# A change to a kernel

A Trainium2 kernel in raw Bass. Each change is traced through the code before it is run; then its result is given, and at the end why.

## The inputs

From the reference program:

~~~python
D_MODEL = 1024
BATCH = 1
SEQ = 2048
DEPTH = 1
DEC_BATCH = 8
DEC_SEQ = 1
PAST_LEN = 8192
PAGE_SIZE = 128
MIX_WIDTH = D_MODEL
ATT_WIDTH = MIX_WIDTH // 2
SSM_WIDTH = MIX_WIDTH - ATT_WIDTH
HEAD_DIM = 64
N_ATT_HEADS = ATT_WIDTH // HEAD_DIM
SSM_GROUP_CH = 16
N_SSM_GROUPS = SSM_WIDTH // SSM_GROUP_CH
SSM_STATE = 64
IN_WIDTH = 3 * ATT_WIDTH + SSM_WIDTH
D_FF = 2816
CONV_W = 3
Q_BLOCK = 128
RMS_EPS = 1e-6
DT_MIN = 1e-3
DT_MAX = 1e-1
SB_BIAS_INIT = -6.0
kernel_name = "hymba_stickbreak_s5_convffn_step"
~~~

The reference program's inputs, by name, type and shape:

~~~text
x_prompt: float32 [1, 2048, 1024]
x_sample: float32 [8, 1, 1024]
cache_k: float32 [1, 640, 128, 8, 64]
cache_v: float32 [1, 640, 128, 8, 64]
state_ssm_re: float32 [1, 8, 32, 64]
state_ssm_im: float32 [1, 8, 32, 64]
state_ffn_conv: float32 [1, 8, 2, 2816]
page_table: int32 [8, 64]
g_pre_mix: float32 [1, 1024]
w_in: float32 [1, 1024, 2048]
sb_bias: float32 [1, 8]
g_att_out: float32 [1, 512]
lam_re: float32 [1, 32, 64]
lam_im: float32 [1, 32, 64]
log_dt: float32 [1, 32]
b_re: float32 [1, 32, 64, 16]
b_im: float32 [1, 32, 64, 16]
c_re: float32 [1, 32, 16, 64]
c_im: float32 [1, 32, 16, 64]
d_skip: float32 [1, 32, 16]
w_glu: float32 [1, 512, 512]
g_ssm_out: float32 [1, 512]
w_out: float32 [1, 1024, 1024]
g_post_mix: float32 [1, 1024]
g_pre_ffn: float32 [1, 1024]
w_gate: float32 [1, 1024, 2816]
w_up: float32 [1, 1024, 2816]
conv_w: float32 [1, 3, 2816]
conv_b: float32 [1, 2816]
w_down: float32 [1, 2816, 1024]
g_post_ffn: float32 [1, 1024]
~~~

## The kernel

This version passes the check below. Parts that the changes do not touch are left out, as marked.

~~~python
import math
from contextlib import ExitStack
import concourse.bass as bass
from concourse import mybir
F32 = mybir.dt.float32
F32R = mybir.dt.float32r
I32 = mybir.dt.int32
ALU = mybir.AluOpType
ACT = mybir.ActivationFunctionType
AX = mybir.AxisListType
P = 128
D = 1024
KD = D // P
T = 2048
NS = 8
NT = T + NS
H, HD = 8, 64
AW = H * HD
QT = AW // P
G, GC, NP = 32, 16, 64
PAIRS = G // 2
L = 8
NC = T // L
FF = 2816
FT = FF // P
# ... lines 26 to 31 stand in the diff
GELU_SET = 11
class Stage:
# ... lines 34 to 40 left out
    def sb(self, name, shape, dt=F32):
        return self.ctx.enter_context(self.nc.sbuf_tensor(f"{self.name}_{name}", shape, dt))
# ... lines 43 to 46 left out
    def sem(self, name):
        self.signals.append(self.nc.alloc_semaphore(name=f"{self.name}_{name}"))
        return self.signals[-1]
    def sems(self, name, n):
        return [self.sem(f"{name}{i}") for i in range(n)]
# ... lines 52 to 63 left out
def project_qku(nc, A, keep, xh, xl):
    with ExitStack() as ctx:
# ... lines 66 to 69 left out
        ktok, kstok = work[:, 0:T].rearrange("p (n c) -> p n c", c=P), work[0:NS, T:T + P]
        k_sb = m.sb("k_sb", [P, NT])
        junk = k_sb[:, 2 * CH:2 * CH + D]
# ... lines 73 to 75 left out
        xg = m.sb("xg", [P, 2, KD, P])
        w = {x: m.sb(f"w{x}", [P, KD, P]) for x in "qku"}
# ... lines 78 to 84 stand in the diff
        normed, turned, gained, x_hi, x_lo = (m.sem(n) for n in ("normed", "turned", "gained", "x_hi", "x_lo"))
        w_hi, w_lo = ({x: m.sem(f"w{x}_{part}") for x in "qku"} for part in ("hi", "lo"))
        w_loaded = {x: m.sem(f"w{x}_loaded") for x in "qku"}
        w_used = m.sem("w_used")
# ... lines 89 to 101 stand in the diff
        def first_evac(x, r):
# ... lines 103 to 108 stand in the diff
                def load_x(t):
                    s, n, _ = place(t)
                    if t >= XS:
                        sp.wait_ge(turned, t - XS + 1)
                    src = x_p[t] if t < LASTX else A["x_sample"].rearrange("b o d -> (b o) d")
# ... lines 114 to 126 left out
                def store_k(i):
                    sp.wait_ge(k_copied, (i + 1) * 5)
                    sp.dma_start(A["k_prompt"][0, 0].rearrange("(n p) h d -> p n (h d)", p=P)[:, :, bass.ds(i * P, P)],
                                 ktok).then_inc(ktok_stored, 16)
                    sp.dma_start(A["k_sample"][0, :, 0].rearrange("b h d -> b (h d)")[:, bass.ds(i * P, P)],
                                 kstok).then_inc(ktok_stored, 16)
# ... lines 133 to 138 stand in the diff
                sp.wait_ge(ktok_stored, 32 * QT)
                for done in (q_stored, k_stored, u_stored):
                    sp.wait_ge(done, 16 * QT)
            @block.gpsimd
            def _(pool):
                pool.memset(ident[:], 0.0).then_inc(consts, 1)
                pool.memset(mhalf[:], -0.5).then_inc(consts, 1)
                pool.memset(eps[:], EPS).then_inc(consts, 1)
                pool.wait_ge(consts, 3)
                pool.affine_select(out=ident[:], in_=ident[:], compare_op=ALU.not_equal, fill=1.0, base=0,
                                   pattern=[[-1, P]], channel_multiplier=1).then_inc(consts, 1)
                for t in range(LASTX + 1):
                    s, n, _ = place(t)
# ... lines 152 to 157 stand in the diff
                    s, n, _ = place(t)
                    act.wait_ge(x_loaded[s], 16 * (t // XS + 1))
                    act.wait_ge(squared, t)
                    act.activation(junk[0:n, :], xt[0:n, s, :], ACT.Square, scale=D ** -0.5,
                                   accum_out=ss[0:n, s, :]).then_inc(squared, 1)
                def high(t):
                    _, n, cols = place(t)
                    act.wait_ge(gained, t + 1)
                    act.activation(xh[:, :, cols], xg[:, t % 2, :, 0:n], ACT.Copy).then_inc(x_hi, 1)
                def split(x, i):
                    act.wait_ge(w_loaded[x], i * 16 + 16)
                    act.activation(wh[x][:], w[x][:], ACT.Copy).then_inc(w_hi[x], 1)
                def first_copy(x, r):
                    o, n = chunk(r)
                    first = r % 2 if r < NCH else T_BANK
                    act.wait_ge(chunk_ready, first_evac(x, r))
                    if x == "q":
                        act.activation(qu_sb[:, o:o + n], bank[:, first, 0:n], ACT.Copy, scale=HD ** -0.5).then_inc(qk_evac, 1)
                    else:
                        if r == 2:
# ... lines 178 to 183 stand in the diff
                for t in range(LASTX + 1):
                    if t + 3 <= LASTX:
# ... lines 186 to 192 left out
                    if s == 1 and r >= 2:
                        first_copy("k", r - 2)
# ... lines 195 to 203 stand in the diff
                        act.wait_ge(chunk_ready, i * 15 + first + tc + 1)
                        act.activation(sb[:, o:o + n], bank[:, tc, 0:n], ACT.Copy, scale=scale).then_inc(qk_evac, 1)
                    act.wait_ge(qk_evac, i * 10 + first + PER)
# ... lines 207 to 209 left out
                def column_tile(i, last, copied):
                    act.wait_ge(u_stored, i * 16)
                    if copied:
                        act.wait_ge(qk_evac, 2 * PER)
# ... lines 214 to 219 left out
                    act.wait_ge(k_turned, i * 5)
                    if copied:
                        store(k_sb, i, k_stored, A["kT"])
                    else:
                        out_copy("k", k_sb, i, PER, k_stored, A["kT"], 1.0)
# ... lines 225 to 230 stand in the diff
                        act.wait_ge(w_used, i * 3 + 3)
                        split("u", i + 1)
                column_tile(0, False, True)
                with act.Fori(1, QT - 1) as i:
                    column_tile(i, False, False)
                column_tile(QT - 1, True, False)
            @block.vector
            def _(dve):
# ... lines 239 to 242 left out
                def gain(t):
                    _, n, _ = place(t)
                    dve.wait_ge(turned, t + 1)
                    if t >= 2:
                        dve.wait_ge(x_lo, t - 1)
# ... lines 248 to 251 left out
                def low(t):
                    _, n, cols = place(t)
                    dve.wait_ge(x_hi, t + 1)
                    dve.tensor_tensor(xl[:, :, cols], xg[:, t % 2, :, 0:n], xh[:, :, cols].bitcast(F32), ALU.subtract
                                      ).then_inc(x_lo, 1)
                def split(x, i):
                    dve.wait_ge(w_hi[x], i + 1)
# ... lines 259 to 264 stand in the diff
                        norm(t + 2)
# ... lines 266 to 270 left out
                low(LASTX)
                u3 = qu_sb[:, 0:T].rearrange("p (t k) -> p t k", t=L)
                def column_tile(i, last):
# ... lines 274 to 277 left out
                    for tc in range(PER):
                        o, n = chunk(tc)
                        dve.wait_ge(chunk_ready, i * 15 + 2 * PER + tc + 1)
                        if tc < NCH:
                            dve.tensor_copy(u3[:, :, tc * (CH // L):(tc + 1) * (CH // L)],
# ... lines 283 to 295 stand in the diff
                with dve.Fori(1, QT - 1) as i:
                    column_tile(i, False)
                column_tile(QT - 1, True)
            @block.tensor
            def _(pe):
                pe.wait_ge(consts, 4)
# ... lines 302 to 311 left out
                def part(x, tc, out, ks):
                    o, n = chunk(tc)
                    for k in ks:
                        for z, (a, t) in enumerate(((wh, xh), (wh, xl), (wl, xh))):
                            last = pe.matmul(out[:, 0:n], a[x][:, k, :], t[:, k, o:o + n],
                                             start=(k == 0 and z == 0), stop=(k == KD - 1 and z == 2))
# ... lines 318 to 331 stand in the diff
                    for s in range(XS):
                        t = XS * (r + 1) + s
                        if t <= LASTX:
                            turn(t)
                        x = "qk"[s // 2]
                        first = r % 2 + (K_BANK if x == "k" else 0)
                        if s % 2 == 0:
                            pe.wait_ge(x_lo, XS * (r + 1))
                            pe.wait_ge(w_lo[x], 1)
                            if r >= 2:
                                pe.wait_ge(qk_evac, first_evac(x, r - 2))
                            part(x, r, bank[:, first, :], range(HALF))
# ... lines 344 to 373 stand in the diff
    b_raw = m.far("b_raw", [P, 2, PAIRS, GC])
# ... lines 375 to 391 left out
    return dict(m=m, raw=raw, c_raw=c_raw, ldt=ldt, b_raw=b_raw, cT=cT, dT=dT, lam=lam, sm=sm, e_base=e_base, ang=ang, cnt=cnt, sc=sc, rho8=rho8, pw=pw, pwd=pwd, bb=bb, CL=CL, tmp=tmp, turn_by=turn_by)
def project_v(nc, A, keep, xh, xl, pre):
    with ExitStack() as ctx:
# ... lines 395 to 398 left out
        v_bank = m.ps("bank", [P, 4, AW])
        bank = m.ps("bank_pre", [P, 3, CH])
        ident = keep["ident"]
# ... lines 402 to 603 left out
        ident = keep["ident"]
# ... lines 605 to 625 left out
        bank = m.ps("bank2", [P, 8, CH])
# ... lines 627 to 905 left out
PP = 2
# ... lines 907 to 913 left out
def stage_attention(nc, A, keep):
# ... lines 915 to 925 left out
    with ExitStack() as ctx:
        m = Stage(nc, ctx, "att")
        ident = keep["ident"]
        NX, NW, NZ = 4, 4, 5
# ... lines 930 to 934 left out
        X = m.sb("X", [P, NX, CH])
        Wt = m.sb("Wt", [P, NW, CH])
        S = m.sb("S", [P, 2, CH])
# ... lines 938 to 944 left out
        one = m.sb("one", [P, 1])
# ... lines 946 to 954 left out
        R = m.sb("R", [P, H, NPG + 1])
# ... lines 956 to 958 left out
        bank = m.ps("bank3", [P, 8, CH])
        O_B, S_B = NZ, 7
        row_loaded, waited = m.sem("row_loaded"), m.sem("waited")
        table_loaded, table_ready = m.sem("table_loaded"), m.sem("table_ready")
        loaded, consts, wide_set = m.sem("loaded3"), m.sem("consts3"), m.sem("wide_set")
# ... lines 964 to 984 left out
        VG = 2 * PP
        QUAD = P // VG
# ... lines 987 to 1014 left out
        with nc.Block() as block:
# ... lines 1016 to 1327 left out
            def _(pe):
# ... lines 1329 to 1360 left out
                def round_(b, steps, first, last_head, rest):
                    for s in steps:
                        if not rest:
# ... lines 1364 to 1372 left out
                            for q, (key, part) in enumerate(((khl, qhh), (kh1, qlb))):
                                mm = pe.matmul(bank[:, s % NZ, o:], key[:, j * P:(j + 1) * P], part[:, c * CH + o:(c + 1) * CH],
                                               start=(q == 0), stop=(q == 1))
                                if q == 0 and diag(s):
                                    pe.matmul(bank[:, s % NZ, o:o + P], ident[:], fillm[:], start=False, stop=False,
                                              skip_group_check=True)
                            mm.then_inc(z_ready, 1)
                        r, u = behind(b, s, LAG, first, rest)
                        if u is not None:
# ... lines 1382 to 1384 left out
                            last = pe.matmul(bank[:, u % NZ, o:], negtri[:], X[:, u % NX, o:], start=False, stop=True,
                                             skip_group_check=True)
                            o2 = o + P if diag(u) else o
                            if o2 < CH:
                                pe.wait_ge(s_part, r * SUMS[-1] + SUMS[u - 1])
                                last = pe.matmul(bank[:, u % NZ, o2:], negones[:], S[:, (u - 1) % 2, o2:], start=False, stop=True,
                                                 skip_group_check=True)
# ... lines 1392 to 1426 left out
def stage_mix(nc, A, keep):
    with ExitStack() as outer:
        mo = Stage(nc, outer, "mix")
        ident, mhalf, eps = keep["ident"], keep["mhalf"], keep["eps"]
        bank = mo.ps("bank", [P, 8, CH])
        woh, wol = mo.sb("woh", [P, KD, D], F32R), mo.sb("wol", [P, KD, D], F32R)
        gm = mo.sb("gm", [P, KD])
        with ExitStack() as ctx:
            m = Stage(nc, ctx, "glu")
            ssT = m.sb("ssT", [P, QT, NT])
            zT = m.sb("zT", [P, QT, NT])
            zh, zl = (m.sb(n, [P, 2, QT, CH], F32R) for n in ("zh", "zl"))
# ... lines 1439 to 1445 stand in the diff
            glu_ready, gate_ready, ss_ready = (m.sem(n) for n in ("glu_ready", "gate_ready", "ss_ready"))
            def chunk(tc):
                return (tc * CH, CH) if tc < NCH else (T, NS)
# ... lines 1449 to 1456 stand in the diff
                    with nc.allow_non_contiguous_dma(reason="gains per partition"):
                        for j, x in enumerate(("g_att_out", "g_ssm_out")):
                            sp.dma_start(gm[:, j * QT:(j + 1) * QT], A[x].rearrange("o (k p) -> p (o k)", p=P)).then_inc(gm_loaded, 16)
                    for k in range(KD):
# ... lines 1461 to 1476 stand in the diff
                            for k in range(QT):
                                for q, (w, z) in enumerate(((wgh, zh), (wgh, zl), (wgl, zh))):
                                    last = pe.matmul(bank[:, i % 4, 0:n], w[:, k, co * P:(co + 1) * P], z[:, tc % 2, k, 0:n],
                                                     start=(k == 0 and q == 0), stop=(k == QT - 1 and q == 2))
                            last.then_inc(glu_ready, 1)
                            i += 1
                @block.scalar
                def _(act):
                    def z_high(tc):
                        o, n = chunk(tc)
                        act.wait_ge(z_loaded[tc], 16)
# ... lines 1488 to 1496 stand in the diff
                        if tc < NCH:
                            z_high(tc + 1)
                        for co in range(QT):
                            act.wait_ge(glu_ready, i + 1)
                            if i >= 2:
                                act.wait_ge(ss_ready, i - 1)
                            act.activation(half[:, i % 2, 0:n], bank[:, i % 4, 0:n], ACT.Sigmoid).then_inc(gate_ready, 1)
                            if tc < NCH and co % 2 == 1:
                                k = i // 2
                                act.wait_ge(wo_scaled, k + 1)
                                act.activation(woh[:, k, :], wo[:, k % 2, :], ACT.Copy).then_inc(wo_hi, 1)
                            i += 1
                @block.vector
# ... lines 1510 to 1521 stand in the diff
                        if tc < NCH:
                            z_low(tc + 1)
                        for co in range(QT):
                            if tc < NCH and co % 2 == 0:
                                k = i // 2
                                dve.wait_ge(gm_loaded, 32)
                                dve.wait_ge(wo_loaded[k % 2], 16 * (k // 2 + 1))
# ... lines 1529 to 1543 left out
        with ExitStack() as ctx:
# ... lines 1545 to 1549 left out
            sq = m.sb("sq", [P, KD, P])
# ... lines 1551 to 1553 left out
            xt = m.sb("xt", [P, 2, KD, P])
            one = m.sb("one", [P, 1])
# ... lines 1556 to 1561 stand in the diff
            y_ready, y_squared, y_scaled = m.sem("y_ready"), m.sem("y_squared"), m.sem("y_scaled")
            x1_ready, x1_squared, xn_ready, turned = m.sem("x1_ready"), m.sem("x1_squared"), m.sem("xn_ready"), m.sem("turned")
            xt_ready = m.sem("xt_ready")
            waited = m.sem("waited")
            x1_stored, xt_stored, one_set = m.sems("x1_stored", 2), m.sems("xt_stored", 2), m.sem("one_set")
            def rows(t):
                return NS if isinstance(t, int) and t == NTL - 1 else P
# ... lines 1569 to 1578 left out
            def before(t, n):
                return not isinstance(t, int) or t < n
            with nc.Block() as block:
# ... lines 1582 to 1621 left out
                def _(pool):
                    pool.memset(one[:], 1.0).then_inc(one_set, 1)
                    def norm(t, s, ready, summed, out, mean, width, done):
                        n = rows(t)
                        v = st[0:n, s]
                        pool.wait_ge(ready, t + 1)
                        pool.tensor_tensor(v[:, out:out + width], v[:, mean:mean + width],
                                           eps[0:n, :].to_broadcast([n, width]), ALU.add).then_inc(summed, 1)
# ... lines 1630 to 1638 stand in the diff
                    tiles(pool, tile)
                @block.scalar
                def _(act):
                    def prepare(t, s):
                        n = rows(t)
# ... lines 1644 to 1646 left out
                        act.activation(sq[:, :, 0:n], mix[:, s, :, 0:n], ACT.Square, scale=AW ** -0.5).then_inc(squared, 1)
# ... lines 1648 to 1719 left out
                    gain(NTL - 1, 0)
                @block.tensor
# ... lines 1722 to 1733 stand in the diff
                        pe.wait_ge(xn_ready, t + 1)
                        if at_least(t, 1):
                            pe.wait_ge(xt_ready, t)
                        for j in range(KD):
                            last = pe.transpose(bank[:, 4 + j // 4, (j % 4) * P:(j % 4) * P + n], xn[0:n, j * P:(j + 1) * P],
# ... lines 1739 to 1745 stand in the diff
                        for j in range(2):
                            if at_least(t, 1):
                                pe.wait_ge(y_ready if j else half_y, t * 2)
                            for c in range(2):
                                for k in range(j * QT, (j + 1) * QT):
                                    for q, (x, w) in enumerate(((mixh, woh), (mixh, wol), (mixl, woh))):
# ... lines 1752 to 1757 stand in the diff
                            turn(t - 1)
                    tiles(pe, tile)
                    turn(NTL - 1)
# ... lines 1761 to 1774 stand in the diff
        xf = stage[:, 2 * KD * P:].rearrange("p (z n) -> p z n", z=2)
        xh, xl = m.sb("xh", [P, KD, CH], F32R), m.sb("xl", [P, KD, CH], F32R)
        wh, wl = m.sb("wh", [P, 2, KD, P], F32R), m.sb("wl", [P, 2, KD, P], F32R)
        wdf = m.sb("wdf", [P, 2, D])
        wdh, wdl = m.sb("wdh", [P, 2, D], F32R), m.sb("wdl", [P, 2, D], F32R)
# ... lines 1780 to 1786 stand in the diff
        small = m.sb("small", [P, 2, NS])
        prm = m.sb("prm", [P, FT, ROWS])
        tails = m.sb("tails", [P, FT, CW - 1 + NS])
        sums = m.sb("sums", [P, 3, D])
        gpost = m.sb("gpost", [P, D])
        st = m.sb("st", [P, TB + 1, 2])
        bank = m.ps("bank", [P, 8, CH])
        G_B, U_B, SD_B, TL_B, S_B = 0, 2, 4, 5, 6
        S_G, S_U = 2 * P, 2 * P + NS
        x1 = (sums[:, 0, :], sums[:, 1, :], wdf[:, 0, :], wdf[:, 1, :])
        fy = (sums[:, 2, :], conv[:].rearrange("p c n -> p (c n)"), sums[:, 2, :], sums[:, 2, :])
        x_slot = (xf[:, 0, :], xf[:, 1, :], wdf[:, 0, 0:CH], wdf[:, 1, 0:CH])
        rows = sums[0:ROWS].rearrange("p k n -> p (k n)")[:, 0:FF]
        last_gates = sums[0:CW - 1 + NS].rearrange("p k n -> p (k n)")[:, 0:FF]
        y_s = gbuf[0:NS, :, CW - 1:]
# ... lines 1802 to 1809 stand in the diff
        wd_hi, wd_lo, wd_used = m.sem("wd_hi"), m.sem("wd_lo"), m.sem("wd_used")
# ... lines 1811 to 1813 left out
        s_made, s_copied, s_ready = m.sem("s_made"), m.sem("s_copied"), m.sem("s_ready")
        s_saved, s_tapped, s_gelu, s_h = m.sem("s_saved"), m.sem("s_tapped"), m.sem("s_gelu"), m.sem("s_h")
        sd_loaded, sd_used, sd_upper, sd_summed, sd_placed = (
            m.sems("sd_loaded", 2), m.sem("sd_used"), m.sem("sd_upper"), m.sem("sd_summed"), m.sem("sd_placed"))
        s_squared, s_mean, s_r, s_scaled, s_y, s_x1, s_stored = (
            m.sem(n) for n in ("s_squared", "s_mean", "s_r", "s_scaled", "s_y", "s_x1", "s_stored"))
        down_ready, squared, mean_ready, r_ready = (m.sem(n) for n in ("down_ready", "squared", "mean_ready", "r_ready"))
        scaled, y_ready, x1_loaded, y_stored = (m.sems(n, TB) for n in ("scaled", "y_ready", "x1_loaded", "y_stored"))
        tails_turned, tails_copied, conv_stored = m.sem("tails_turned"), m.sem("tails_copied"), m.sem("conv_stored")
        waited = m.sem("waited")
# ... lines 1824 to 1845 left out
        with nc.Block() as block:
# ... lines 1847 to 1989 left out
            def _(pe):
# ... lines 1991 to 1994 left out
                def one_block(b, last):
                    def channels(j, f):
# ... lines 1997 to 2002 left out
                        for k in range(KD):
                            if f == 0 and j == 0:
                                pe.wait_ge(x_lo, b * KD + k + 1)
                            for n, (w, x) in enumerate(((wh, xh), (wh, xl), (wl, xh))):
                                mm = pe.matmul(bank[:, first + f % 2, :], w[:, j, k, :], x[:, k, :],
                                               start=(k == 0 and n == 0), stop=(k == KD - 1 and n == 2))
                        mm.then_inc(done, 1)
                    def sample_channels(f):
# ... lines 2011 to 2014 left out
                        if f < 2:
                            pe.wait_ge(scaled[3], b)
                            pe.wait_ge(xs_loaded, 16)
                        else:
                            pe.wait_ge(s_h, f - 1)
                        for j in range(2) if f == 0 else (None,):
                            cols = slice(0, 2 * P) if j is None else slice(j * P, (j + 1) * P)
                            for k in range(KD):
                                q = k % GRP
                                mm = pe.matmul(bank[q * QUAD:(q + 1) * QUAD, S_B + f % 2, cols], xs[:, k, :],
                                               wf[:, :, k, :] if j is None else w0_s[j][:, k, :],
                                               start=(k < GRP), stop=(k >= KD - GRP), skip_group_check=True)
# ... lines 2027 to 2034 stand in the diff
                        mm.then_inc(s_ready, 1)
                    def sample_down(f):
                        if f == 0:
                            pe.wait_ge(scaled[2], b)
                            pe.wait_ge(hs_zeroed, 1)
# ... lines 2040 to 2042 left out
                        for p in range(2):
                            w = wdf[:, p, :] if f < FT - 2 else stage[:, p * D:(p + 1) * D]
                            for c in range(2):
                                q = 2 * p + c
                                mm = pe.matmul(bank[q * QUAD:(q + 1) * QUAD, SD_B, :], hs[:, f + p, :], w[:, c * CH:(c + 1) * CH],
                                               start=(f == 0), stop=(f == FT - 2), skip_group_check=True)
                        mm.then_inc(sd_used, 2)
                    def turn_tails(c):
# ... lines 2051 to 2057 left out
                        for f in range(GRP * c, end):
                            mm = pe.transpose(bank[0:CW - 1 + NS, TL_B, (f % GRP) * P:(f % GRP + 1) * P], tails[:, f, :], ident[:])
# ... lines 2060 to 2072 left out
                    for f in range(FT):
# ... lines 2074 to 2079 left out
                        for t in order:
# ... lines 2081 to 2096 left out
                            for n, (x, w) in enumerate(((hh, wdh), (hh, wdl), (hl, wdh))):
                                for c in range(2):
                                    mm = pe.matmul(bank[:, 2 * t + c, :], x[:, f, cols], w[:, sl, c * CH:(c + 1) * CH],
# ... lines 2100 to 2194 left out
            def _(dve):
                ts, tt, stt = dve.tensor_scalar, dve.tensor_tensor, dve.scalar_tensor_tensor
                def split(j, n):
                    dve.wait_ge(w_hi[j], n + 1)
                    tt(wl[:, j], wf[:, j], wh[:, j].bitcast(F32), ALU.subtract).then_inc(w_lo[j], 1)
                def split_down(b, f):
                    dve.wait_ge(wd_hi, b * FT + f + 1)
                    tt(wdl[:, f % 2, :], wdf[:, f % 2, :], wdh[:, f % 2, :].bitcast(F32), ALU.subtract).then_inc(wd_lo, 1)
                def split_x(b, k):
                    slot = k % 4 if isinstance(b, int) and b == 0 else k % 2
                    dve.wait_ge(x_hi, b * KD + k + 1)
                    tt(xl[:, k, :], x_slot[slot], xh[:, k, :].bitcast(F32), ALU.subtract).then_inc(x_lo, 1)
                split(0, 0)
# ... lines 2208 to 2214 stand in the diff
                dve.wait_ge(tails_zeroed, 1)
                dve.wait_ge(hs_zeroed, 1)
                dve.wait_ge(g_loaded, 16)
                def one_block(b, last):
                    def taps(f, s, g, end):
                        at = bass.ds(f + s, 1)
                        one = lambda x: x[:, at].rearrange("p o n -> p (o n)")
# ... lines 2222 to 2303 left out
def hybrid_layer(nc, A):
    for name, shape in (("qT", [AW, NT]), ("kT", [AW, NT]), ("uT", [AW, NT]), ("zT", [AW, NT]), ("attT", [AW, NT]),
                        ("ssT", [AW, NT]), ("x1", [NT, D]), ("xnT", [D, NT])):
# ... lines 2307 to 2313 stand in the diff
        stage_attention(nc, A, keep)
        stage_mix(nc, A, keep)
        stage_ffn(nc, A, keep)
_INS = ("x_prompt", "x_sample", "cache_k", "cache_v", "state_ssm_re", "state_ssm_im", "state_ffn_conv", "page_table",
        "g_pre_mix", "w_in", "sb_bias", "g_att_out", "lam_re", "lam_im", "log_dt", "b_re", "b_im", "c_re", "c_im", "d_skip",
        "w_glu", "g_ssm_out", "w_out", "g_post_mix", "g_pre_ffn", "w_gate", "w_up", "conv_w", "conv_b", "w_down", "g_post_ffn")
_OUTS = (("y_prompt", (1, T, D)), ("y_sample", (NS, 1, D)),
# ... lines 2321 to 2330 left out
    arrays, A = {}, {}
# ... lines 2332 to 2334 left out
        A[name] = nc.dram_tensor(f"in_{name}_dram", a.shape, mybir.dt.from_np(a.dtype), kind="ExternalInput").ap()
    for name, shape in _OUTS:
        A[name] = nc.dram_tensor(f"out_{name}_dram", shape, F32, kind="ExternalOutput").ap()
# ... lines 2338 to 2340 left out
~~~

## The check

Each version is built for the chip and then run in the instruction-level simulator with its race detector on. The run must end, and the outputs must be finite and agree with the reference within bounds. A version can fail by a data race, a semaphore race, a deadlock, NaN or inf, wrong values, a read of memory that it has not written, or a refusal by the build. The simulator fills memory that was never written with NaN and refuses most reads of bytes that still belong to an earlier tile.

## Change 1, to the kernel above

~~~diff
--- before.py
+++ after.py
@@ -26,6 +26,8 @@
 PAGE = 128
 NPG = 64
 CH = 512
+GRP = 4
+QUAD = P // GRP
 NCH = T // CH
 EPS = 1e-6
 EXP_LN_SET = 6
@@ -78,7 +80,8 @@
         wh, wl = ({x: m.sb(f"w{x}{part}", [P, KD, P], F32R) for x in "qku"} for part in ("h", "l"))
         qu_sb = m.sb("qu_sb", [P, NT])
         bank = m.ps("bank", [P, 8, CH])
-        ident, mhalf, eps = keep["ident"], keep["mhalf"], keep["eps"]
+        s_rows = m.sb("s_rows", [P, 2, P])
+        ident, mhalf, eps, sel = keep["ident"], keep["mhalf"], keep["eps"], keep["sel"]
         x_loaded = m.sems("x_loaded", XS)
         g_loaded = m.sem("g_loaded")
         squared, rms_steps, rms_ready = m.sem("squared"), m.sem("rms_steps"), m.sem("rms_ready")
@@ -89,13 +92,15 @@
         chunk_ready, qk_evac, u_evac = m.sem("chunk_ready"), m.sem("qk_evac"), m.sem("u_evac")
         q_stored, k_stored, u_stored = m.sem("q_stored"), m.sem("k_stored"), m.sem("u_stored")
         k_turned, k_copied, ktok_stored = m.sem("k_turned"), m.sem("k_copied"), m.sem("ktok_stored")
-        consts = m.sem("consts")
+        consts, waited = m.sem("consts"), m.sem("waited")
+        sel_set, s_padded, s_made, s_copied = (m.sem(n) for n in ("sel_set", "s_padded", "s_made", "s_copied"))
         w_in = A["w_in"][0].rearrange("(k p) c -> p k c", p=P)
         w_col = {"q": 0, "k": AW, "u": 3 * AW}
         x_p = A["x_prompt"][0].rearrange("(n p) d -> n p d", p=P)
         LASTX = T // P
         PER = 5
-        K_BANK, T_BANK = 2, 4
+        xs = xg[:, LASTX % 2, :, 0:QUAD]
+        K_BANK, T_BANK, S_BANK = 2, 4, 7
         HALF = KD // 2
         def place(t):
             return (t % XS, P, slice(t * P, (t + 1) * P)) if t < LASTX else (t % XS, NS, slice(T, NT))
@@ -103,6 +108,8 @@
             return (2 * r if r < NCH else 2 * NCH) + (1 if x == "q" else 2)
         def chunk(tc):
             return (tc * CH, CH) if tc < NCH else (T, NS)
+        def sample_cols(n):
+            return slice((n + 1) * P, (n + 2) * P)
         with nc.Block() as block:
             @block.sync
             def _(sp):
@@ -133,6 +140,8 @@
                 with sp.Fori(0, QT - 1) as i:
                     for n, x in enumerate("qku"):
                         sp.wait_ge(w_lo[x], i + 1)
+                        sp.nop().then_inc(waited, 1)
+                        sp.wait_ge(s_made, i * 3 + n + 1)
                         sp.dma_start(w[x][:], w_in[:, :, bass.ds((i + 1) * P + w_col[x], P)]).then_inc(w_loaded[x], 16)
                     store_k(i)
                 store_k(QT - 1)
@@ -152,6 +161,8 @@
                     pool.wait_ge(squared, t + 1)
                     rsqrt_mean(pool, rms_steps, t, rms[0:n, s, :], ss[0:n, s, :], eps[0:n, :], mhalf[0:n, :]
                                ).then_inc(rms_ready, 1)
+                pool.wait_ge(x_lo, LASTX - 1)
+                pool.memset(xg[:, LASTX % 2, :, NS:QUAD], 0.0).then_inc(s_padded, 1)
             @block.scalar
             def _(act):
                 def square(t):
@@ -178,6 +189,9 @@
                             act.wait_ge(squared, LASTX + 1)
                         second = K_BANK + first if r < NCH else T_BANK + 1
                         act.activation(k_sb[:, o:o + n], bank[:, second, 0:n], ACT.Copy).then_inc(qk_evac, 1)
+                def sample_copy(i, n, after=0):
+                    act.wait_ge(s_made, i * 3 + n + 1 + after)
+                    act.activation(s_rows[:, n % 2, :], bank[:, S_BANK, sample_cols(n)], ACT.Copy).then_inc(s_copied, 1)
                 act.wait_ge(consts, 4)
                 for t in range(3):
                     square(t)
@@ -195,9 +209,12 @@
                 first_copy("k", 2)
                 first_copy("q", 3)
                 first_copy("k", 3)
+                sample_copy(0, 0, 1)
+                sample_copy(0, 1)
                 first_copy("q", NCH)
                 first_copy("k", NCH)
                 def out_copy(x, sb, i, first, stored, dram, scale):
+                    sample_copy(i, first // PER)
                     act.wait_ge(stored, i * 16)
                     for tc in range(PER):
                         o, n = chunk(tc)
@@ -225,6 +242,7 @@
                     if not last:
                         act.wait_ge(w_used, i * 3 + 2)
                         split("k", i + 1)
+                    sample_copy(i, 2)
                     act.wait_ge(u_evac, (i + 1) * PER)
                     act.dma_start(A["uT"][bass.ds(i * P, P), :], qu_sb[:]).then_inc(u_stored, 16)
                     if not last:
@@ -259,6 +277,8 @@
                     dve.tensor_tensor(wl[x][:], w[x][:], wh[x][:].bitcast(F32), ALU.subtract).then_inc(w_lo[x], 1)
                 norm(0)
                 norm(1)
+                dve.wait_ge(consts, 4)
+                dve.tensor_reduce(sel[:], ident[:].rearrange("p (g c) -> p c g", g=GRP)[:, 0:NS, :], AX.X, ALU.add).then_inc(sel_set, 1)
                 dve.wait_ge(g_loaded, 16)
                 for t in range(LASTX + 1):
                     if t + 2 <= LASTX:
@@ -283,13 +303,15 @@
                                             bank[:, tc, :].rearrange("p (k t) -> p t k", t=L)).then_inc(u_evac, 1)
                         else:
                             dve.tensor_copy(qu_sb[:, o:o + n], bank[:, tc, 0:n]).then_inc(u_evac, 1)
-                    dve.wait_ge(ktok_stored, i * 32)
-                    for b in range(4):
-                        dve.wait_ge(k_turned, i * 5 + b + 1)
-                        dve.tensor_copy(ktok[:, 4 * b:4 * b + 4, :],
-                                        bank[:, 5 + b % 2, :].rearrange("p (n c) -> p n c", c=P)).then_inc(k_copied, 1)
-                    dve.wait_ge(k_turned, i * 5 + 5)
-                    dve.tensor_copy(kstok, bank[0:NS, 7, 0:P]).then_inc(k_copied, 1)
+                        if tc == 0:
+                            dve.wait_ge(ktok_stored, i * 32)
+                        for b in range(2 * tc, 2 * tc + 2) if tc < 2 else ():
+                            dve.wait_ge(k_turned, i * 5 + b + 1)
+                            dve.tensor_copy(ktok[:, 4 * b:4 * b + 4, :],
+                                            bank[:, 5 + b % 2, :].rearrange("p (n c) -> p n c", c=P)).then_inc(k_copied, 1)
+                        if tc == 1:
+                            dve.wait_ge(k_turned, i * 5 + 5)
+                            dve.tensor_copy(kstok, bank[0:NS, 7, 0:P]).then_inc(k_copied, 1)
                     if not last:
                         split("u", i + 1)
                 column_tile(0, False)
@@ -318,14 +340,27 @@
                     return last
                 def product(x, tc, out):
                     part(x, tc, out, range(KD)).then_inc(chunk_ready, 1)
-                def turn_keys(i):
-                    for b in range(4):
+                def sample_part(x, n):
+                    for k in range(KD):
+                        q = k % GRP
+                        mm = pe.matmul(bank[q * QUAD:(q + 1) * QUAD, S_BANK, sample_cols(n)], xs[:, k, :], w[x][:, k, :],
+                                       start=(k < GRP), stop=(k >= KD - GRP), skip_group_check=True)
+                    mm.then_inc(s_made, 1)
+                def sample_sum(i, n, out):
+                    pe.wait_ge(s_copied, i * 3 + n + 1)
+                    pe.matmul(out[:, 0:NS], s_rows[:, n % 2, :], sel[:], start=True, stop=True).then_inc(chunk_ready, 1)
+                def turn_keys(i, part):
+                    if part == 0:
+                        pe.wait_ge(qk_evac, i * 10 + 2 * PER)
+                    for b in range(2 * part, 2 * part + 2):
                         pe.wait_ge(k_copied, i * 5 if b < 2 else i * 5 + b - 1)
                         for j in range(4):
                             last = pe.transpose(bank[:, 5 + b % 2, j * P:(j + 1) * P],
                                                 k_sb[:, (4 * b + j) * P:(4 * b + j + 1) * P], ident[:])
                         last.then_inc(k_turned, 1)
-                    pe.transpose(bank[0:NS, 7, 0:P], k_sb[:, T:NT], ident[:]).then_inc(k_turned, 1)
+                    if part == 1:
+                        pe.wait_ge(s_copied, i * 3 + 3)
+                        pe.transpose(bank[0:NS, 7, 0:P], k_sb[:, T:NT], ident[:]).then_inc(k_turned, 1)
                 for t in range(XS):
                     turn(t)
                 for r in range(NCH):
@@ -344,30 +379,45 @@
                         else:
                             part(x, r, bank[:, first, :], range(HALF, KD)).then_inc(chunk_ready, 1)
                 pe.wait_ge(x_lo, LASTX + 1)
+                pe.wait_ge(s_padded, 1)
+                pe.wait_ge(sel_set, 1)
                 for n, x in enumerate("qk"):
-                    product(x, NCH, bank[:, T_BANK + n, :])
+                    sample_part(x, n)
+                for n, x in enumerate("qk"):
+                    sample_sum(0, n, bank[:, T_BANK + n, :])
                     pe.wait_ge(chunk_ready, 2 * NCH + n + 1)
                     pe.nop().then_inc(w_used, 1)
                 pe.wait_ge(w_lo["u"], 1)
+                sample_part("u", 2)
                 for tc in range(PER):
                     pe.wait_ge(qk_evac, first_evac("q", NCH) if tc == NCH else first_evac("k", tc) if tc >= K_BANK else first_evac("q", tc + 2))
-                    product("u", tc, bank[:, tc, :])
+                    if tc == NCH:
+                        sample_sum(0, 2, bank[:, tc, :])
+                    else:
+                        product("u", tc, bank[:, tc, :])
+                    if tc < 2:
+                        turn_keys(0, tc)
                 pe.wait_ge(chunk_ready, 3 * PER)
                 pe.nop().then_inc(w_used, 1)
-                pe.wait_ge(qk_evac, 2 * PER)
-                turn_keys(0)
                 with pe.Fori(1, QT) as i:
                     for n, x in enumerate("qku"):
                         pe.wait_ge(w_lo[x], i + 1)
+                        if n == 0:
+                            pe.wait_ge(k_copied, i * 5)
+                        sample_part(x, n)
                         for tc in range(PER):
                             if n == 0:
                                 pe.wait_ge(u_evac, i * PER)
                             else:
                                 pe.wait_ge(qk_evac, i * 10 + (n - 1) * PER + tc + 1)
-                            product(x, tc, bank[:, tc, :])
+                            if tc == NCH:
+                                sample_sum(i, n, bank[:, tc, :])
+                            else:
+                                product(x, tc, bank[:, tc, :])
+                            if n == 2 and tc < 2:
+                                turn_keys(i, tc)
                         pe.wait_ge(chunk_ready, i * 15 + (n + 1) * PER)
                         pe.nop().then_inc(w_used, 1)
-                    turn_keys(i)
 def ssm_tables(nc, ctx):
     m = Stage(nc, ctx, "pre")
     ldt = m.far("ldt", [PAIRS, 2])
@@ -1439,7 +1489,8 @@
             wo = m.sb("wo", [P, 2, D])
             wg, wgh, wgl = m.sb("wg", [P, QT, AW]), m.sb("wgh", [P, QT, AW], F32R), m.sb("wgl", [P, QT, AW], F32R)
             half = m.sb("half", [P, 2, CH])
-            z_loaded, wg_loaded, wo_loaded = m.sems("z_loaded", NCH + 1), m.sem("wg_loaded"), m.sems("wo_loaded", 2)
+            z_loaded, wg_loaded, wo_loaded = m.sems("z_loaded", NCH + 1), m.sems("wg_loaded", QT), m.sems("wo_loaded", 2)
+            z0_loaded, z0_hi, z0_lo = m.sems("z0_loaded", QT), m.sem("z0_hi"), m.sem("z0_lo")
             gm_loaded = m.sem("gm_loaded")
             ss_stored, wg_hi, wg_lo, z_hi, z_lo = (m.sem(n) for n in ("ss_stored", "wg_hi", "wg_lo", "z_hi", "z_lo"))
             wo_scaled, wo_hi, wo_lo = m.sem("wo_scaled"), m.sem("wo_hi"), m.sem("wo_lo")
@@ -1449,8 +1500,10 @@
             with nc.Block() as block:
                 @block.sync
                 def _(sp):
-                    sp.dma_start(wg[:], A["w_glu"][0].rearrange("(k p) c -> p k c", p=P)).then_inc(wg_loaded, 16)
-                    for tc in range(NCH + 1):
+                    for k in range(QT):
+                        sp.dma_start(wg[:, k, :], A["w_glu"][0, k * P:(k + 1) * P, :]).then_inc(wg_loaded[k], 16)
+                        sp.dma_start(zT[:, k, 0:CH], A["zT"][k * P:(k + 1) * P, 0:CH]).then_inc(z0_loaded[k], 16)
+                    for tc in range(1, NCH + 1):
                         o, n = chunk(tc)
                         sp.dma_start(zT[:, :, o:o + n], A["zT"].rearrange("(k p) n -> p k n", p=P)[:, :, o:o + n]
                                      ).then_inc(z_loaded[tc], 16)
@@ -1461,16 +1514,27 @@
                         if k >= 2:
                             sp.wait_ge(wo_lo, k - 1)
                         sp.dma_start(wo[:, k % 2, :], A["w_out"][0, k * P:(k + 1) * P, :]).then_inc(wo_loaded[k % 2], 16)
+                    for co in range(QT):
+                        sp.wait_ge(ss_ready, QT * (NCH - 1) + co + 1)
+                        sp.dma_start(A["ssT"][co * P:(co + 1) * P, 0:T], ssT[:, co, 0:T]).then_inc(ss_stored, 16)
                     sp.wait_ge(ss_ready, QT * (NCH + 1))
-                    sp.dma_start(A["ssT"].rearrange("(j p) n -> p j n", p=P), ssT[:]).then_inc(ss_stored, 16)
-                    sp.wait_ge(ss_stored, 16)
+                    sp.dma_start(A["ssT"].rearrange("(j p) n -> p j n", p=P)[:, :, T:NT], ssT[:, :, T:NT]).then_inc(ss_stored, 16)
+                    sp.wait_ge(ss_stored, 16 * (QT + 1))
                 @block.tensor
                 def _(pe):
-                    pe.wait_ge(wg_lo, 1)
-                    i = 0
-                    for tc in range(NCH + 1):
+                    for k in range(QT):
+                        pe.wait_ge(wg_lo, k + 1)
+                        pe.wait_ge(z0_lo, k + 1)
+                        for co in range(QT):
+                            for q, (w, z) in enumerate(((wgh, zh), (wgh, zl), (wgl, zh))):
+                                last = pe.matmul(bank[:, co, :], w[:, k, co * P:(co + 1) * P], z[:, 0, k, :],
+                                                 start=(k == 0 and q == 0), stop=(k == QT - 1 and q == 2))
+                            if k == QT - 1:
+                                last.then_inc(glu_ready, 1)
+                    i = QT
+                    for tc in range(1, NCH + 1):
                         o, n = chunk(tc)
-                        pe.wait_ge(z_lo, tc + 1)
+                        pe.wait_ge(z_lo, tc)
                         for co in range(QT):
                             if i >= 4:
                                 pe.wait_ge(gate_ready, i - 3)
@@ -1488,9 +1552,11 @@
                         if tc >= 2:
                             act.wait_ge(glu_ready, (tc - 1) * QT)
                         act.activation(zh[:, tc % 2, :, 0:n], zT[:, :, o:o + n], ACT.Copy).then_inc(z_hi, 1)
-                    act.wait_ge(wg_loaded, 16)
-                    act.activation(wgh[:], wg[:], ACT.Copy).then_inc(wg_hi, 1)
-                    z_high(0)
+                    for k in range(QT):
+                        act.wait_ge(wg_loaded[k], 16)
+                        act.activation(wgh[:, k, :], wg[:, k, :], ACT.Copy).then_inc(wg_hi, 1)
+                        act.wait_ge(z0_loaded[k], 16)
+                        act.activation(zh[:, 0, k, :], zT[:, k, 0:CH], ACT.Copy).then_inc(z0_hi, 1)
                     i = 0
                     for tc in range(NCH + 1):
                         o, n = chunk(tc)
@@ -1510,12 +1576,14 @@
                 def _(dve):
                     def z_low(tc):
                         o, n = chunk(tc)
-                        dve.wait_ge(z_hi, tc + 1)
+                        dve.wait_ge(z_hi, tc)
                         dve.tensor_tensor(zl[:, tc % 2, :, 0:n], zT[:, :, o:o + n], zh[:, tc % 2, :, 0:n].bitcast(F32), ALU.subtract
                                           ).then_inc(z_lo, 1)
-                    dve.wait_ge(wg_hi, 1)
-                    dve.tensor_tensor(wgl[:], wg[:], wgh[:].bitcast(F32), ALU.subtract).then_inc(wg_lo, 1)
-                    z_low(0)
+                    for k in range(QT):
+                        dve.wait_ge(wg_hi, k + 1)
+                        dve.tensor_tensor(wgl[:, k, :], wg[:, k, :], wgh[:, k, :].bitcast(F32), ALU.subtract).then_inc(wg_lo, 1)
+                        dve.wait_ge(z0_hi, k + 1)
+                        dve.tensor_tensor(zl[:, 0, k, :], zT[:, k, 0:CH], zh[:, 0, k, :].bitcast(F32), ALU.subtract).then_inc(z0_lo, 1)
                     i = 0
                     for tc in range(NCH + 1):
                         o, n = chunk(tc)
@@ -1556,6 +1624,7 @@
             st = m.sb("st", [P, 2, 8])
             g_loaded, mix_loaded, x_loaded = m.sem("g_loaded"), m.sems("mix_loaded", 2), m.sems("x_loaded", 2)
             squared, sums_ready, sums_copied = m.sem("squared"), m.sem("sums_ready"), m.sem("sums_copied")
+            halved, folded = m.sem("halved"), m.sem("folded")
             r_sum, ry_sum, rx_sum, r_ready, ry_ready, rx_ready = (
                 m.sem(n) for n in ("r_sum", "ry_sum", "rx_sum", "r_ready", "ry_ready", "rx_ready"))
             mix_hi, mix_lo, mixed, half_y = m.sem("mix_hi"), m.sem("mix_lo"), m.sem("mixed"), m.sem("half_y")
@@ -1630,9 +1699,18 @@
                         pool.wait_ge(summed, t + 1)
                         pool.tensor_tensor(v[:, out:out + width], v[:, out:out + width],
                                            mhalf[0:n, :].to_broadcast([n, width]), ALU.pow).then_inc(done, 1)
+                    def fold(t):
+                        n = rows(t)
+                        part = sq[:].rearrange("p (j k) t -> p j k t", k=QT)
+                        pool.wait_ge(squared, t + 1)
+                        pool.tensor_tensor(part[:, :, 0:2, 0:n], part[:, :, 0:2, 0:n], part[:, :, 2:4, 0:n], ALU.add).then_inc(halved, 1)
+                        pool.wait_ge(halved, t + 1)
+                        pool.tensor_tensor(part[:, :, 0, 0:n], part[:, :, 0, 0:n], part[:, :, 1, 0:n], ALU.add).then_inc(folded, 1)
+                    fold(0)
                     norm(0, 0, sums_copied, r_sum, 2, 0, 2, r_ready)
                     def tile(t, s):
                         if before(t, NTL - 1):
+                            fold(t + 1)
                             norm(t + 1, 1 - s, sums_copied, r_sum, 2, 0, 2, r_ready)
                         norm(t, s, y_squared, ry_sum, 5, 4, 1, ry_ready)
                         norm(t, s, x1_squared, rx_sum, 7, 6, 1, rx_ready)
@@ -1722,12 +1800,11 @@
                 def _(pe):
                     def sums(t):
                         n = rows(t)
-                        pe.wait_ge(squared, t + 1)
+                        pe.wait_ge(folded, t + 1)
                         if at_least(t, 1):
                             pe.wait_ge(sums_copied, t)
                         for j in range(2):
-                            for k in range(QT):
-                                last = pe.matmul(bank[0:n, 7, j:j + 1], sq[:, j * QT + k, 0:n], one[:], start=(k == 0), stop=(k == QT - 1))
+                            last = pe.matmul(bank[0:n, 7, j:j + 1], sq[:, j * QT, 0:n], one[:], start=True, stop=True)
                         last.then_inc(sums_ready, 1)
                     def turn(t):
                         n = rows(t)
@@ -1739,7 +1816,6 @@
                                                 ident[0:n, 0:n])
                         last.then_inc(turned, 1)
                     pe.wait_ge(one_set, 1)
-                    sums(0)
                     def tile(t, s):
                         n = rows(t)
                         pe.wait_ge(mix_lo, t + 1)
@@ -1752,6 +1828,8 @@
                                         last = pe.matmul(bank[0:n, 2 * j + c, :], x[:, s, k, 0:n], w[:, k, c * CH:(c + 1) * CH],
                                                          start=(k == j * QT and q == 0), stop=(k == j * QT + QT - 1 and q == 2))
                             last.then_inc(mixed, 1)
+                            if j == 0 and before(t, 1):
+                                sums(t)
                         if before(t, NTL - 1):
                             sums(t + 1)
                         if at_least(t, 1):
@@ -1761,14 +1839,12 @@
 def stage_ffn(nc, A, keep):
     with ExitStack() as ctx:
         m = Stage(nc, ctx, "ffn")
-        ident, mhalf, eps = keep["ident"], keep["mhalf"], keep["eps"]
+        ident, mhalf, eps, sel = keep["ident"], keep["mhalf"], keep["eps"], keep["sel"]
         BL = NCH
         TB = CH // P
         CW = 3
         ROWS = NS * (CW - 1) + CW + 1
         TAP, BIAS = NS * (CW - 1), ROWS - 1
-        GRP = 4
-        QUAD = P // GRP
         LASTB = BL - 1
         stage = m.sb("stage", [P, 2 * KD * P + 2 * CH])
         wf = stage[:, 0:2 * KD * P].rearrange("p (j k c) -> p j k c", j=2, k=KD)
@@ -1780,7 +1856,6 @@
         hh, hl = m.sb("hh", [P, FT, CH], F32R), m.sb("hl", [P, FT, CH], F32R)
         hs = m.sb("hs", [P, FT, QUAD])
         xs = m.sb("xs", [P, KD, QUAD])
-        sel = m.sb("sel", [P, NS])
         gbuf = m.sb("gbuf", [P, 2, CW - 1 + CH])
         conv = m.sb("conv", [P, 2, CH])
         s_rows = m.sb("s_rows", [P, 2, 2, P])
@@ -1802,8 +1877,7 @@
         x1_s = stage[0:NS, 0:D]
         w0_s = [x.rearrange("p (k c) -> p k c", k=KD) for x in (stage[:, 2 * KD * P:], sums[:, 0, :])]
         rows_loaded, g_loaded, w0_loaded = m.sem("rows_loaded"), m.sem("g_loaded"), m.sem("w0_loaded")
-        tails_zeroed, hs_zeroed, xs_zeroed, xs_loaded, sel_set = (
-            m.sem(n) for n in ("tails_zeroed", "hs_zeroed", "xs_zeroed", "xs_loaded", "sel_set"))
+        tails_zeroed, hs_zeroed, xs_zeroed, xs_loaded = (m.sem(n) for n in ("tails_zeroed", "hs_zeroed", "xs_zeroed", "xs_loaded"))
         rows_turned, prm_ready = m.sem("rows_turned"), m.sem("prm_ready")
         x_loaded, w_loaded, wd_loaded = m.sems("x_loaded", 4), m.sems("w_loaded", 2), m.sems("wd_loaded", 2)
         x_hi, x_lo, w_hi, w_lo = m.sem("x_hi"), m.sem("x_lo"), m.sems("w_hi", 2), m.sems("w_lo", 2)
@@ -2027,8 +2101,6 @@
                         mm.then_inc(s_made, 1)
                     def turn_samples(f):
                         pe.wait_ge(s_copied, f + 1)
-                        if f == 0:
-                            pe.wait_ge(sel_set, 1)
                         for q in range(2):
                             mm = pe.matmul(bank[:, S_B + f % 2, S_G + q * NS:S_G + (q + 1) * NS], s_rows[:, f % 2, q, :],
                                            sel[:], start=True, stop=True, skip_group_check=True)
@@ -2208,7 +2280,6 @@
                 for k in range(KD):
                     split_x(0, k)
                 split(1, 0)
-                dve.tensor_reduce(sel[:], ident[:].rearrange("p (g c) -> p c g", g=GRP)[:, 0:NS, :], AX.X, ALU.add).then_inc(sel_set, 1)
                 dve.wait_ge(rows_turned, FT)
                 dve.tensor_copy(prm[:], bank[:, S_B, 0:FT * ROWS].rearrange("p (f r) -> p f r", r=ROWS)).then_inc(prm_ready, 1)
                 dve.wait_ge(prm_ready, 1)
@@ -2307,7 +2378,7 @@
         A[name] = nc.dram_tensor(name + "_dram", shape, F32).ap()
     with ExitStack() as ctx:
         m = Stage(nc, ctx, "kept")
-        keep = dict(ident=m.sb("ident", [P, P]), mhalf=m.sb("mhalf", [P, 1]), eps=m.sb("eps", [P, 1]))
+        keep = dict(ident=m.sb("ident", [P, P]), mhalf=m.sb("mhalf", [P, 1]), eps=m.sb("eps", [P, 1]), sel=m.sb("sel", [P, NS]))
         with ExitStack() as later:
             pre = stage_project(nc, A, keep, later)
             stage_ssm(nc, A, keep, pre)
~~~

### Trace

1. Hunks in order.
   - Constants: `GRP`, `QUAD` become global.
   - QKU: adds `s_rows`, `sel`, `xs` (a view of `xg` slot 0), `S_BANK` 7, and semaphores `waited`, `sel_set`, `s_padded`, `s_made`, `s_copied`.
   - SP waits on `s_made`; Pool pads `xg`; ACT gains `sample_copy`; DVE builds `sel` and interleaves its key copies; PE gains `sample_part`, `sample_sum` and a split `turn_keys`.
   - Mix, first half: `w_glu`, the first z chunk and the `ssT` stores are split by k or co.
   - Mix, second half: Pool gains `fold` (`halved`, `folded`); PE `sums` does one matmul per half; `sums(0)` moves into `tile`.
   - FFN: its own `sel` and `sel_set` go; `keep` gains `sel`.

2. Is `xs` fully written before PE reads it? `LASTX` = 16, so it is slot 0. Pool waits `x_lo` >= 15, which is `low(14)`, the last earlier user of slot 0, and zeroes columns 8:32. `gain(16)` writes columns 0:8, which are disjoint. PE waits `x_lo` >= 17, `s_padded` and `sel_set`. Columns 0:32 are then written and nothing printed reuses `xg`.

3. Is the arithmetic right? For each k, a 128x32 stationary and a 128x128 moving operand go to quadrant k % 4. k = 0..3 start and k = 4..7 stop, so each quadrant holds half of one pair. `sel[p,c]` sums `ident[p, g*32+c]` over g and is 1 where p % 32 == c. The product of `s_rows` and `sel` is [128 channels, 8 tokens], the layout `product` gave. The padded tokens give zeros. All operands are F32.

4. Bank 7, first trip. `sample_part` writes q to columns 128:256 and k to 256:384. Can ACT read q while PE writes k? `sample_copy(0, 0, 1)` waits `s_made` >= 2, after both. The u part follows both `sample_sum` calls, which wait `s_copied` 1 and 2. The key transpose into columns 0:128 waits `s_copied` >= 3. A start clears bits, not data, per the Trainium skill's PSUM page, and the earlier group is complete by then.

5. Bank 7, trip i = 2. `sample_part("q")` waits `k_copied` >= 10, so DVE's `kstok` read of trip 1 is done. The k part follows `s_copied` >= 7, the u part follows 8, and the transpose follows 9. The last trip, i = 3, uses 15 and then 10, 11, 12. Slot 0 of `s_rows` is rewritten for n = 2 only after `s_made` of the u part; matmuls complete in program order, so the q sum has already read it.

6. Can these waits cycle? At i = 0 the PE stops in `turn_keys(0, 1)` for `s_copied` 3. ACT reaches `sample_copy(0, 2)` after `split("k", 1)`, which needs `w_used` 2 (raised before the u part) and SP's reload of k, which needs `s_made` 2. DVE runs u0, keys 0 and 1, u1, keys 2 and 3, the order in which PE produces them. `turn_keys` part 0 waits `qk_evac` i*10 + 10, which depends on no u product of the same trip. No cycle appears.

7. Key banks and weights. Bank 5 held the k samples; the same `qk_evac` 10 frees it. The `w[x]` reload now reads `s_made` i*3 + n + 1, so the new F32 reader is covered. `k_sb` is overwritten behind `act.wait_ge(k_turned, i * 5)`, and the fifth increment is the sample transpose.

8. Space in QKU grows by 1,024 bytes for `s_rows` and 32 for `sel`. The sizes of `work` and some others are not printed, so no total can be formed.

9. Mix, first half. For k = 0..3 the PE accumulates into banks 0..3, one start per bank, and `glu_ready` reaches 4. The loop resumes with i = 4 and waits `gate_ready` >= 1 for bank 0. `z_hi` and `z_lo` now count from tc = 1, and both waits use `tc`. The `ssT` store of co waits `ss_ready` >= 12 + co + 1, which is chunk 3 of that co; the final wait is 16 * 5 = 80. These counts agree.

10. `fold` on Pool works in SBUF: `squared` t + 1, add 2:4 into 0:2, `halved`, add 1 into 0, `folded`. PE then reads `sq[:, 0]` and `sq[:, 4]` with the ones column. The same sum results.

11. Where does `sums` run now? In `tile`: `if j == 0 and before(t, 1): sums(t)`, plus the kept `if before(t, NTL - 1): sums(t + 1)`. The intent is t = 0 only. But `before` is `return not isinstance(t, int) or t < n`, true for every t that is not a Python int.

12. Is t ever a loop register? The body of `tiles` is left out. Yet `rows` tests `isinstance(t, int)`, `before` has a branch for non-ints, and `tile` takes a separate slot `s`, needless if every t were an int. These printed lines point to a `Fori` over the middle tiles with ends peeled. `before(t, NTL - 1)` is right there; `before(t, 1)` is not.

13. Run a middle tile, t = 5.
    - Tile 4 issued `sums(5)`, taking its `sums_ready` increment.
    - Tile 5, after its j = 0 matmuls, issues `sums(5)` again. Its waits, `folded` >= 6 and `sums_copied` >= 5, already held at the first call.
    - `sq` is one buffer. Once the first `sums(5)` has reported, the ACT square of tile 6 may write `sq`, and `fold(6)` may add into it. Nothing makes them wait for the second read.
    - The second write to `bank[0:n, 7, 0:2]` is likewise unordered against the copy of the first result out of bank 7, since it does not wait for `sums_copied` 6.
    - `sums_ready` also gains two counts per middle tile, so later waits on it pass early.

14. Could it hang instead? The extra call waits only on values already due, and surplus counts make waiters early, not late. Wrong numbers are possible too, but unordered access comes first.

15. FFN: `sel` is written by DVE in the projection stage and read stages later from `keep`. The name and bytes match, and the removed wait belonged to the removed write.

16. The sample path and GLU changes close. The doubled `sums(t)` in middle tiles leaves `sq` and bank 7 without order between engines. The forecast is a data race in the output-mix stage, with a hidden fully unrolled `tiles` the only printed-side doubt.

Verdict before the run: it fails with a data race (chance of passing: 10 in 100).

### Result

The version failed with a data race.

~~~text
PsumBankConflict: PSUM bank conflict (core 0): PE WRITE(mix_bank) and the earlier DVE READ(mix_bank) both use PSUM bank 7, partitions 0-31, and nothing orders them: the earlier instruction is DVE instruction #1661 and engine PE is only synchronized with DVE instructions through #1658.
Prior Instruction I-12880 : DVE TensorTensor wait:S[norm_sums_ready]>=3 out=[dt.float32@norm_st_set:[[16, 128], [1, 2]]] in=[dt.float32@mix_bank_set+3584:[[4096, 128], [1, 2]], dt.float32@norm_one_set:[[1, 128], [0, 2]]] op=AluOpType.mult  update:S[norm_sums_copied]++1
Current Instruction I-13195 :  PE Matmult wait:S[norm_sums_copied]>=R[PE_tmp_13161] out=[dt.float32@mix_bank_set+3584:[[4096, 128], [1, 1]]] in=[dt.float32@norm_one_set:[[1, 128], [1, 1]], dt.float32@norm_sq_set:[[1024, 128], [1, 128]]] start_tensor_calc=True stop_tensor_calc=True tile_size=(128, 128) tile_position=(0, 0) 
~~~

## Trying a fix

Steps 11 to 13 found it: `before(t, 1)` holds for a loop register. The register wait on `norm_sums_copied` marks likely the repeated `sums(2)`, unordered after DVE #1661, which copies bank 7 at `sums_ready` 3; PE knows DVE only through #1658. The guard must select integer zero alone.

~~~diff
--- before.py
+++ after.py
@@ -1829,5 +1829,5 @@
                                                          start=(k == j * QT and q == 0), stop=(k == j * QT + QT - 1 and q == 2))
                             last.then_inc(mixed, 1)
-                            if j == 0 and before(t, 1):
+                            if j == 0 and isinstance(t, int) and t == 0:
                                 sums(t)
                         if before(t, NTL - 1):
~~~

Each tile now gets one `sums` call: tile 0 its own, every later one from the tile before, so `sums_ready` rises once per tile and each write of bank 7 follows the previous copy. No wait or space changes. The failing run had already passed the projection, the GLU and the first `fold` calls. The remaining risk is the unexecuted end of the mix and the FFN with the kept `sel`, whose name and layout agree. Chance of passing: 88 in 100.

The patched version passed the check.

The run confirms the cure: with one `sums` call per tile, the check passes to the end, the FFN with the kept `sel` included. It does not test the `sq` pair alone, and the patched version was not run on a chip. Nothing is given up: tile 0 keeps its new place for `sums(0)`, and `before(t, NTL - 1)` is right as printed. That the repeat was `sums(2)` remains a guess at the left-out `tiles`.

## Why change 1 failed

Two engines' accesses to one PSUM bank and quadrant must be ordered, by the message and the Trainium skill's PSUM page. Before the change `sums(0)` stood outside `tile`, and each `sums(t + 1)` waited for the copy of the sums before it. By that page a TensorE write overlapping such a VectorE read raises an error and can return wrong data, so a chip is exposed when the two overlap (not run).

The trace in hindsight. The forecast was right, and steps 11 to 13 decided it. One phrase of step 3 is false: quadrant q sums both k = q and k = q + 4, so it holds the whole of one pair, a quarter of the contraction, and not "half of one pair". The conclusion of that step stands, because `sel` adds the four quadrants, and the forecast does not rest on it.

Step 12 inferred the loop from printed type tests, since `tiles` is left out; the register wait in the message settles that. Step 13 worked t = 5, while the reported pair fits t = 2, by the same arithmetic. Its claim on `sq`, that nothing holds the later writers back, rests partly on left-out lines of `prepare`, and the message does not name that pair. The bank 7 claim is the one confirmed. The patched version has no second `sums(t)` in the loop, so neither pair arises from it there.

To carry over. When a change adds a guard meant for the first trip inside a body that also runs under a register loop, evaluate the helper for a non-int index: one that returns true for registers repeats the work each trip, here behind waits that had already passed at the earlier call.
